# A change to a kernel

A Trainium2 kernel in raw Bass for eight cores. Each change is traced through the code before it is run; then its result is given, and at the end why.

## The inputs

From the reference program:

~~~python
D_MODEL = 1024
BATCH = 8
SEQ = 2048
DEPTH = 1
DEC_BATCH = 128
DEC_SEQ = 8
PAST_LEN = 16384
POOL_WINDOWS = (2, 4, 8, 16)
N_POOL_GROUPS = len(POOL_WINDOWS)
POOL_GROUP = D_MODEL // 8
D_POOL = N_POOL_GROUPS * POOL_GROUP
POOL_BUF = max(POOL_WINDOWS) - 1
HEAD_DIM = 128
D_HGRN = D_MODEL
N_HEADS = D_HGRN // HEAD_DIM
CHUNK = 64
D_FF = ((8 * D_MODEL // 3 + 255) // 256) * 256
D_IN = D_POOL + 4 * D_HGRN + 2 * D_MODEL
ALPHA = (2.0 * DEPTH) ** 0.25
BETA = (8.0 * DEPTH) ** -0.25
LN_EPS = 1e-5
RMS_EPS = 1e-6
def setup_inputs(seed: int = 0) -> dict:
    key = jax.random.key(seed)
    ks = jax.random.split(key, 24)
    nrm = lambda k, shape, s: jax.random.normal(k, shape, jnp.float32) * s
    Dl = DEPTH
    return {
        "x_prompt": nrm(ks[0], (BATCH, SEQ, D_MODEL), 1.0),
        "x_sample": nrm(ks[1], (DEC_BATCH, DEC_SEQ, D_MODEL), 1.0),
        "state_pool": nrm(ks[2], (Dl, DEC_BATCH, POOL_BUF, D_POOL), 1.0),
        "state_hgrn": nrm(ks[3], (Dl, DEC_BATCH, N_HEADS, HEAD_DIM, HEAD_DIM), 0.5),
        "c_prompt": nrm(ks[4], (BATCH, D_MODEL), 1.0),
        "c_sample": nrm(ks[5], (DEC_BATCH, D_MODEL), 1.0),
        "w_ada": nrm(ks[6], (Dl, D_MODEL, 6 * D_MODEL), 0.5 * D_MODEL ** -0.5),
        "b_ada": nrm(ks[7], (Dl, 6 * D_MODEL), 0.01),
        "w_in": nrm(ks[8], (Dl, D_MODEL, D_IN), D_MODEL ** -0.5),
        "w_pool_grp": nrm(ks[9], (Dl, N_POOL_GROUPS, POOL_GROUP, POOL_GROUP), POOL_GROUP ** -0.5),
        "pool_scale": 1.0 + nrm(ks[10], (Dl, D_POOL), 0.1),
        "lb_logits": nrm(ks[11], (Dl + 1, D_HGRN), 0.1),
        "hgrn_norm_w": 1.0 + nrm(ks[12], (Dl, D_HGRN), 0.1),
        "w_a": nrm(ks[13], (Dl, D_POOL, D_MODEL), BETA * D_POOL ** -0.5),
        "w_b": nrm(ks[14], (Dl, D_HGRN, D_MODEL), BETA * D_HGRN ** -0.5),
        "w_out": nrm(ks[15], (Dl, D_MODEL, D_MODEL), BETA * D_MODEL ** -0.5),
        "ln1_g": 1.0 + nrm(ks[16], (Dl, D_MODEL), 0.1),
        "ln1_b": nrm(ks[17], (Dl, D_MODEL), 0.01),
        "w_gate": nrm(ks[18], (Dl, D_MODEL, D_FF), D_MODEL ** -0.5),
        "w_up": nrm(ks[19], (Dl, D_MODEL, D_FF), D_MODEL ** -0.5),
        "w_down": nrm(ks[20], (Dl, D_FF, D_MODEL), BETA * D_FF ** -0.5),
        "ln2_g": 1.0 + nrm(ks[21], (Dl, D_MODEL), 0.1),
        "ln2_b": nrm(ks[22], (Dl, D_MODEL), 0.01),
    }
~~~

## The kernel

This version passes the check below. Parts that the changes do not touch are left out, as marked.

~~~python
import numpy as np
from contextlib import ExitStack
import concourse.bass as bass
import concourse.mybir as mybir
from concourse.bass_utils import run_bass_kernel_spmd
F32 = mybir.dt.float32
BF16 = mybir.dt.bfloat16
I32 = mybir.dt.int32
AF = mybir.ActivationFunctionType
ALU = mybir.AluOpType
ALPHA = 2.0 ** 0.25
LN_EPS = 1e-5
# ... lines 13 to 15 left out
NT = 2176
NWB = 6
NSTG = 3
NCONS = 1104
TILES = [(0, 512), (512, 512), (1024, 512), (1536, 512), (2048, 128)]
def build_nc():
    nc = bass.Bass("TRN2", target_bir_lowering=False)
    din = lambda n, s: nc.dram_tensor(n, list(s), F32, kind="ExternalInput").ap()
    dout = lambda n, s: nc.dram_tensor(n, list(s), F32, kind="ExternalOutput").ap()
# ... lines 25 to 37 left out
    d_spT = din("spT", [128, 4, 16, 15])
    d_shg = din("shg", [16, 8, 128, 128])
    o_yT = dout("yT", [128, 8, NT])
    o_zpp = dout("zpp", [128, 4, 15])
# ... lines 42 to 46 left out
    with es:
        ARENA_F = 53200
        arena = es.enter_context(nc.sbuf_tensor("arena", [128, ARENA_F], F32))
        apos = [0]
        def carve_at(off, nel, dt):
            nb = nel * (2 if dt == BF16 else 4)
            assert off % 4 == 0 and off + nb <= ARENA_F * 4, "arena overflow"
            a = arena[:, off // 4:(off + nb + 3) // 4]
            return a.bitcast(BF16)[:, :nel] if dt == BF16 else a
        def carve(nel, dt):
            off = apos[0]
            apos[0] += (nel * (2 if dt == BF16 else 4) + 63) // 64 * 64
            return carve_at(off, nel, dt)
        v3 = lambda a, n0: a.rearrange("p (a b) -> p a b", a=n0)
        s3 = lambda a: a.rearrange("p (a b) -> p a b", a=16)
        CONS = carve(NCONS, F32)
        SMALL = carve(64, F32)
# ... lines 64 to 71 left out
        WPG = v3(carve(512, BF16), 4)
        Z32 = carve(128, F32)
# ... lines 74 to 76 left out
        WBF = [carve(2048, BF16) for _ in range(NWB)]
# ... lines 78 to 81 left out
        UT = v3(carve(8 * NT, BF16), 8)
        HT = UT
        yhg_off = apos[0]
        YHG = v3(carve(8 * NT, BF16), 8)
# ... lines 86 to 106 left out
        SBF = [v3(carve(8 * 128, BF16), 8) for _ in range(3)]
        NHP = [carve(128, F32) for _ in range(2)]
        RS = [carve(17, F32) for _ in range(2)]
# ... lines 110 to 112 left out
        RSB = [v3(carve(36, BF16), 2) for _ in range(2)]
        h_end = apos[0]
        XIN = [v3(carve_at(yhg_off + i * 16384, 4096, F32), 8) for i in range(2)]
        WPGS = carve_at(yhg_off, 512, F32)
        apos[0] = g_off
# ... lines 118 to 136 stand in the diff
        TS1 = carve_at(x2_off + 12288 + 8192, 1024, F32)
        late_off = yhg_off + 64 * 1024
        AT, S_off = [], late_off + 12 * 1024
        for u in range(22):
            row = []
            for ti in range(4):
                if u >= 6:
                    off = yhg_off + (16 * ti + u - 6) * 1024
                elif u >= 4:
                    off = late_off + (4 + 2 * ti + u - 4) * 1024
                elif ti == 3:
# ... lines 148 to 157 left out
        WD = [carve_at(x2_off + 12288 + i * 2816, 1408, BF16) for i in range(4)]
# ... lines 159 to 168 left out
        INVC = v3(CONS[:, 400:464], 4)
        E64, E8 = CONS[:, 464:976], CONS[:, 976:1104]
        PSC = SMALL[:, 0:4]
# ... lines 172 to 174 left out
        PS = [es.enter_context(nc.psum_tensor("PS%d" % i, [128, 512], F32)) for i in range(8)]
# ... lines 176 to 179 left out
        units, UI = [], {}
# ... lines 181 to 212 left out
        wslot = lambda w: WBF[w % NWB] if w < wd0 else WD[w - wd0]
        HJ = [(h, t) for h in range(8) for t in range(5)]
        NJ = len(HJ)
# ... lines 216 to 232 left out
        def ring(kind, i, sem, v):
            RI[(kind, i)] = len(RO)
            RO.append((kind, i))
            RC.append((sem, v))
# ... lines 237 to 241 left out
        for it in range(NJ + LAGY + 1):
# ... lines 243 to 249 left out
            if 0 <= it - LAGY < NJ:
                ring("rb", it - LAGY, "y", it - LAGY + 1)
            if it < NJ and it % 5 == 4:
# ... lines 253 to 255 left out
        freed = {}
        for i in range(24):
            freed[UI[("ada", i)]] = ("mod", i + 1)
        for h in range(8):
            freed[UI[("q", h)]] = ("pg", 5 * h + 5)
# ... lines 261 to 269 stand in the diff
        FO += [(u, ti) for u in (2, 3) for ti in range(3)] + [(u, 3) for u in range(4)] + [(u, 4) for u in range(4)]
        FSTEP = {}
        for f, o in enumerate((19, 22, 27, 30, 40, 40, 41, 42, 43, 44, 45, 46, 47, 48, 49, 50)):
            FSTEP.setdefault(o, []).append(f)
# ... lines 274 to 277 left out
        FPREV, before = [], {}
        for f in range(110):
            FPREV.append(before.get(FSET[f]))
            before[FSET[f]] = f
            freed[UI[("gu", FO[f][0])]] = ("ff", 2 * f + 2)
        names = ["cst", "sml", "ctl", "bad", "wpl", "setup", "sct", "wpgc", "co", "mod", "modt", "modx", "cast", "xi0", "xi1", "u", "us",
                 "pf", "pq", "pg", "pv", "ktt", "att", "kv", "po", "rs", "rb",
# ... lines 285 to 291 stand in the diff
        s = {n: es.enter_context(nc.semaphore(n)) for n in names}
        LAGS = {0: (3, 6, 4, 7), 1: (1, 3, 2, 4)}
        def ln_steps(which, kind):
            lp, lb, ls, lq = LAGS[which]
            at = {}
            for ti in range(5):
                if kind == "pair":
                    for k in range(8):
                        at.setdefault(8 * ti + k + lp, []).append(("pair", ti, k))
                    at.setdefault(8 * ti + 7 + lb, []).append(("bcast", ti, 0))
                if kind == "dve":
# ... lines 303 to 313 left out
        def _(e):
            def unit_ready(w):
                e.wait_ge(s["cast"], w + 1)
# ... lines 317 to 322 left out
            def mm8(out, wv, col, act, c0, n, sem, kc=8):
                for k in range(kc):
                    i = e.matmul(out, lhsT=wv[:, k, col:col + 128], rhs=act[:, k, c0:c0 + n], start=k == 0, stop=k == kc - 1)
                i.then_inc(sem, 1)
            def mods(i):
# ... lines 328 to 330 left out
                bk = rbank("mod", i)
# ... lines 332 to 335 left out
            def scores(i):
# ... lines 337 to 339 left out
                if i:
                    e.wait_ge(s["kc"], i)
# ... lines 342 to 354 left out
            def states(i):
                h, t = HJ[i]
                e.wait_ge(s["kc"], i + 1)
                e.wait_ge(s["vt"], i + 1)
                if i:
                    e.wait_ge(s["st"], ST0[i])
                    if h:
                        e.wait_ge(s["sa"], 4 * h)
# ... lines 363 to 366 left out
                else:
                    e.wait_ge(s["vx"], h + 1)
                    for g in range(4):
                        if g >= 2:
                            e.wait_ge(s["sa"], 4 * h + g - 1)
                        e.matmul(PS[5 + g % 2][:, :], lhsT=KTT[g * 32:(g + 1) * 32, 0, :], rhs=VX[g * 32:(g + 1) * 32, :, :],
                                 start=True, stop=True).then_inc(s["kv"], 1)
            def outs(i):
# ... lines 375 to 377 left out
                if i:
                    e.wait_ge(s["t1"], i)
                    e.wait_ge(s["os"], i)
# ... lines 381 to 397 left out
            def sums(i):
                nt = TILES[HJ[i][1]][1] // 128
                e.wait_ge(s["os"], i + 1)
# ... lines 401 to 405 left out
            def spread(i):
                h, t = HJ[i]
                nt = TILES[t][1] // 128
                bk = rbank("rb", i)
                e.wait_ge(s["nv"], 15 * (h + 1))
                for ti in range(nt):
# ... lines 412 to 417 stand in the diff
                mods(i)
            def decay_in(i):
                h, t = HJ[i]
                c0, n = TILES[t]
                bk = rbank("f", i)
                unit_ready(UI[("q", h)])
                if h == 0:
                    e.wait_ge(s["u"], t + 1)
                mm8(bk[:, :n], v3(wslot(UI[("q", h)]), 8), 128, UT, c0, n, s["pf"])
            decay_in(0)
            for it in range(NJ + LAGY + 1):
# ... lines 429 to 440 left out
                if i < NJ:
                    bk = rbank("g", i)
# ... lines 443 to 446 left out
                if i < NJ:
                    bk = rbank("v", i)
                    for ti in range(n // 128):
                        for k in range(8):
                            m = e.matmul(bk[:, ti * 128:(ti + 1) * 128], lhsT=UT[:, k, c0 + ti * 128:c0 + (ti + 1) * 128], rhs=vo[:, k, 0:128], start=k == 0, stop=k == 7)
                    m.then_inc(s["pv"], 1)
                if 0 <= it - 2 < NJ:
                    sums(it - 2)
                if 0 <= it - LAGY < NJ:
                    spread(it - LAGY)
# ... lines 457 to 496 stand in the diff
                if kind == "pair":
                    m = 8 * c + k
                    ring_ = RBD if which else RBQ
                    if k == 0 and c:
                        e.wait_ge(s["lnv"], c)
                    for z_ in range(2):
                        e.wait_ge(s["rbq"], 2 * m + 1 + z_)
                        for tt in range(nt):
                            i = e.matmul(PS[4][:, 4 * z_ + tt:4 * z_ + tt + 1], lhsT=ring_[2 * (m % 4) + z_][:, tt * 128:(tt + 1) * 128], rhs=ONESB[:, 0:1], start=k == 0 and z_ == 0 and tt == 0, stop=k == 7 and z_ == 1 and tt == nt - 1)
# ... lines 506 to 527 left out
            e.wait_ge(s["mrg"], 40)
# ... lines 529 to 562 left out
        def _(e):
            done = [0]
            def cast_to(w1):
                while done[0] <= min(w1, NU - 1):
                    w = done[0]
                    done[0] += 1
                    nel = units[w][1]
                    e.wait_ge(s["stg%d" % stg_slot[w]], 16 * stg_cnt[w])
                    if NWB <= w < wd0:
                        sem, v = freed[w - NWB]
                        e.wait_ge(s[sem], v)
                    if w >= wd0 + 4:
                        e.wait_ge(s["ff"], 220)
                    e.activation(out=wslot(w)[:, :nel], in_=STG[stg_slot[w]][:, :nel], func=AF.Copy).then_inc(s["cast"], 1)
            def copy_kt(i):
# ... lines 578 to 582 left out
                e.activation(out=KTT[:, :nt, :], in_=pkb[:, :nt, :], func=AF.Copy).then_inc(s["kc"], 1)
            def squares(i):
# ... lines 585 to 588 left out
                e.activation(out=OSQ[:, :n], in_=PS[7][:, :n], func=AF.Square).then_inc(s["os"], 1)
            def state_copies(i):
                h, t = HJ[i]
                if t < 4:
                    for z_ in range(2):
                        e.wait_ge(s["st"], ST0[i] + 4 * z_ + 4)
                        if i >= 2:
                            e.wait_ge(s["po"], i - 1)
                        e.activation(out=SBF[NP[i] % 3][:, 4 * z_:4 * z_ + 4, :], in_=SH[:, 4 * z_:4 * z_ + 4, :], func=AF.Copy).then_inc(s["sb"], 1)
                    if t == 3:
                        if h >= 2:
                            e.wait_ge(s["nps"], 16 * (h - 1))
                        e.activation(out=NHP[h % 2], in_=SH[:, 7, :], func=AF.Identity, scale=C1[:, h:h + 1]).then_inc(s["np"], 1)
            e.wait_ge(s["wpl"], 16)
            e.activation(out=WPG, in_=v3(WPGS, 4), func=AF.Copy).then_inc(s["wpgc"], 1)
# ... lines 604 to 606 left out
            e.activation(out=TMP8, in_=TMP8, func=AF.Tanh, scale=0.5).then_inc(s["sct"], 1)
# ... lines 608 to 610 left out
            def decay_f(i):
# ... lines 612 to 616 left out
                e.activation(out=FA[i % 2][:, :n], in_=PS[RI[("f", i)] % NRING][:, :n], func=AF.Tanh, scale=0.5).then_inc(s["th"], 1)
# ... lines 618 to 620 left out
                e.activation(out=FF[i % 2][:, :n], in_=FA[i % 2][:, :n], func=AF.Identity, scale=C1[:, h:h + 1], bias=C0[:, h:h + 1]).then_inc(s["fa"], 1)
            decay_f(0)
            for it in range(NJ + 2):
# ... lines 624 to 646 left out
                if i < NJ:
# ... lines 648 to 652 left out
                    e.activation(out=VT[i % 3][:, :n // 128, :], in_=v3(PS[RI[("v", i)] % NRING][:, :n], n // 128), func=AF.Copy, scale=-1.0).then_inc(s["vt"], 1)
                    if t == 3:
                        e.wait_ge(s["s0l"], 16 * (h + 1))
                        if h:
                            e.wait_ge(s["po"], 5 * h)
# ... lines 658 to 694 stand in the diff
                X = XD[ti] if which else XR[ti % 3]
                if kind == "pair":
                    m = 8 * c + k
                    ring_ = RBD if which else RBQ
# ... lines 699 to 701 left out
                    e.activation(out=ring_[2 * (m % 4)][:, :n], in_=X[:, k, :n], func=AF.Copy).then_inc(s["rbq"], 1)
# ... lines 703 to 705 left out
                for kk in (2 * k, 2 * k + 1):
                    if which:
                        e.activation(out=X[:, kk, :n], in_=X[:, kk, :n], func=AF.Identity, scale=LG2[:, kk:kk + 1], bias=LB2[:, kk:kk + 1]).then_inc(s["yl"], 1)
                    elif ti < 4:
                        e.activation(out=HT[:, kk, TILES[ti][0]:TILES[ti][0] + n], in_=X[:, kk, :n], func=AF.Identity, scale=GS[:, kk:kk + 1], bias=BS[:, kk:kk + 1]).then_inc(s["ht"], 1)
            def gate(f):
                n = TILES[FO[f][1]][1]
                e.wait_ge(s["ff"], 2 * f + 1)
                if f >= 2:
# ... lines 715 to 721 stand in the diff
                for part in steps.get(o, []):
                    ln_part(0, part)
                if o in (2, 4):
                    cast_to(UI[("gu", o // 2 - 1)])
                if o == 39:
                    cast_to(UI[("gu", 3)])
                if o in (41, 43):
                    cast_to(UI[("gu", o // 2 - 16)])
# ... lines 730 to 744 left out
        def _(e):
            TT = lambda out, in0, in1, op: e.tensor_tensor(out=out, in0=in0, in1=in1, op=op)
            STT = lambda out, in0, sc, in1, op0, op1: e.scalar_tensor_tensor(out=out, in0=in0, scalar=sc, in1=in1, op0=op0, op1=op1)
# ... lines 748 to 752 left out
            def seq(i):
                i.then_inc(s["dv"], 1)
                nseq[0] += 1
            def seq_wait():
                e.wait_ge(s["dv"], nseq[0])
            def mods(i):
                e.wait_ge(s["mod"], i + 1)
                TT(MODT[:, 2 * i:2 * i + 2, :], v3(PS[RI[("mod", i)] % NRING][:, 0:34], 2), BADAT[:, 2 * i:2 * i + 2].unsqueeze(2).to_broadcast([128, 2, 17]), ALU.add).then_inc(s["modt"], 1)
            def phase1(t):
# ... lines 762 to 768 left out
                else:
                    xs = X[:, :, 0:128]
                    seq(TT(x8(xs), x8(xs), mrow8(8), ALU.mult))
                    seq_wait()
                    TT(x8(UT[:, :, c0:c0 + n]), x8(xs), mrow8(0), ALU.add).then_inc(s["u"], 1)
            def mask(i):
# ... lines 775 to 781 left out
                TT(AM[i % 2][:, :nt, :], v3(PS[3][:, :n], nt), MK.unsqueeze(1).to_broadcast([128, nt, 128]), ALU.mult).then_inc(s["am"], 1)
            def decay(i):
# ... lines 784 to 789 left out
                if i >= 2:
                    e.wait_ge(s["st"], ST0[i - 1])
# ... lines 792 to 804 left out
                STT(QD[i % 3][:, :n], QS[i % 2][:, :n], C1[:, h:h + 1], P[:, :n], ALU.mult, ALU.mult).then_inc(s["qd"], 1)
# ... lines 806 to 808 left out
                STT(KT[i % 2][:, :n], FA[i % 2][:, :n], -1.0, RR[:, :n], ALU.add, ALU.mult).then_inc(s["kt"], 1)
                if t == 4:
                    if h:
                        e.wait_ge(s["po"], i - 4)
                    TT(QX, QS[i % 2][:, :n], P[:, :n], ALU.mult).then_inc(s["qx"], 1)
            def states(i):
                h, t = HJ[i]
                if t < 4:
                    e.wait_ge(s["kv"], KV0[i] + 8)
                    for c in range(8):
                        if ST0[i] + c:
                            e.wait_ge(s["st"], ST0[i] + c)
# ... lines 821 to 825 left out
                        STT(SH[:, c, :], src, PP[i % 2][:, c * 64 + 63:c * 64 + 64], PS[5 + c % 2][:, (c // 2) * 128:(c // 2 + 1) * 128], ALU.mult, ALU.add).then_inc(s["st"], 1)
                        next(root[0], None)
                else:
                    for g in range(4):
                        e.wait_ge(s["kv"], KV0[i] + g + 1)
                        e.wait_ge(s["s0p"], h + 1)
                        STT(S0[:, g * 4:(g + 1) * 4, :], v3(PS[5 + g % 2][:, :], 4), C1[:, h:h + 1], S0[:, g * 4:(g + 1) * 4, :], ALU.mult, ALU.add).then_inc(s["sa"], 1)
            def gated(i):
                h, t = HJ[i]
                c0, n = TILES[t]
                e.wait_ge(s["os"], i + 1)
                e.wait_ge(s["sg"], i + 1)
                STT(T1[h % 2][:, c0:c0 + n], PS[7][:, :n], NW2[:, h:h + 1], SG[i % 3][:, :n], ALU.mult, ALU.mult).then_inc(s["t1"], 1)
            def row_sums(i):
# ... lines 840 to 842 left out
                TS(RS[h % 2][:, 4 * t:4 * t + nt], PS[4][:, 256:256 + nt], 128.0 * RMS_EPS, None, ALU.add).then_inc(s["rsc"], 1)
            def rsqrt_head(h):
# ... lines 845 to 850 left out
                TS(RY.bitcast(I32), RY.bitcast(I32), -1, 0x5f3759df, ALU.mult, ALU.add).then_inc(nw, 1)
# ... lines 852 to 855 left out
                for _ in range(3):
                    e.wait_ge(nw, v)
                    TT(RT, RY, RY, ALU.mult).then_inc(nw, 1)
                    yield
                    e.wait_ge(nw, v + 1)
                    TT(RT, RT, RH, ALU.mult).then_inc(nw, 1)
                    yield
                    e.wait_ge(nw, v + 2)
                    STT(RY, RT, 1.5, RY, ALU.add, ALU.mult).then_inc(nw, 1)
# ... lines 865 to 872 left out
                TT(RT, RY, B[:, 0, 0:17], ALU.subtract).then_inc(nw, 1)
# ... lines 874 to 877 left out
            def normed(i):
# ... lines 879 to 882 left out
                TT(YHG[:, h, c0:c0 + n], T1[h % 2][:, c0:c0 + n], PS[RI[("rb", i)] % NRING][:, :n], ALU.mult).then_inc(s["y"], 1)
# ... lines 884 to 888 left out
            e.memset(Z32, 0.0).then_inc(s["setup"], 1)
# ... lines 890 to 893 left out
            TT(TMP8, SMALL[:, 4:12], SMALL[:, 12:20], ALU.subtract).then_inc(s["co"], 1)
            e.wait_ge(s["sct"], 2)
            TS(C0, TMP8, 0.25, 0.75, ALU.mult, ALU.add).then_inc(s["co"], 1)
            TS(C1, TMP8, -0.25, 0.25, ALU.mult, ALU.add).then_inc(s["co"], 1)
# ... lines 898 to 902 left out
            TS(MODT[:, 8:16, :], MODT[:, 8:16, :], 1.0, None, ALU.add).then_inc(s["modx"], 1)
# ... lines 904 to 931 left out
            TS(MODT[:, 32:40, :], MODT[:, 32:40, :], 1.0, None, ALU.add).then_inc(s["modx"], 1)
# ... lines 933 to 936 left out
            TT(gcol(GS), gcol(LG1), MODT[:, 32:40, 0:1], ALU.mult).then_inc(s["modx"], 1)
            seq(TT(gcol(BS), gcol(LB1), MODT[:, 32:40, 0:1], ALU.mult))
            seq_wait()
            TT(gcol(BS), gcol(BS), MODT[:, 24:32, 0:1], ALU.add).then_inc(s["modx"], 1)
            e.wait_ge(s["y"], NJ)
            e.wait_ge(s["sb"], SB0[NJ])
# ... lines 943 to 995 stand in the diff
                nt = n // 128
                X = XD[ti] if which else XR[ti % 3]
                mean, rstd = LNC[:, 0:nt], LNC[:, 4:4 + nt]
                msq, var, hx, lo = [LNC[:, 8 + 8 * a_:8 + 8 * a_ + nt] for a_ in range(4)]
                if kind == "small":
                    e.wait_ge(s["lns"], 8 * c + 8)
                    seq(TS(mean, PS[4][:, 0:nt], 1.0 / 1024, None, ALU.mult))
                    seq_wait()
                    seq(TT(msq, mean, mean, ALU.mult))
                    seq_wait()
                    STT(var, PS[4][:, 4:4 + nt], 1.0 / 1024, msq, ALU.mult, ALU.subtract).then_inc(s["lnv"], 1)
                    e.wait_ge(s["lnv"], c + 1)
                    seq(TS(var, var, EPS2, None, ALU.add))
                    seq_wait()
                    seq(TS(rstd.bitcast(I32), var.bitcast(I32), 1, None, ALU.arith_shift_right))
                    seq_wait()
                    seq(TS(rstd.bitcast(I32), rstd.bitcast(I32), -1, 0x5f3759df, ALU.mult, ALU.add))
                    seq(TS(hx, var, -0.5, None, ALU.mult))
                    for _ in range(3):
                        seq_wait()
                        seq(TT(msq, rstd, rstd, ALU.mult))
                        seq_wait()
                        seq(TT(msq, msq, hx, ALU.mult))
                        seq_wait()
                        seq(STT(rstd, msq, 1.5, rstd, ALU.add, ALU.mult))
                    seq_wait()
# ... lines 1022 to 1025 left out
                    seq_wait()
                    seq(TT(L, V, SPL[:, 0, :], ALU.subtract))
                    seq_wait()
                    seq(e.tensor_copy(out=SPL[:, 1, :], in_=L))
                    seq_wait()
                    seq(TT(L, L, SPL[:, 1, :], ALU.subtract))
                    seq_wait()
# ... lines 1033 to 1037 left out
                TT(xs, xs, PS[6][:, :n].unsqueeze(1).to_broadcast([128, 2, n]), ALU.subtract).then_inc(s["lnm"], 1)
                e.wait_ge(s["lnm"], 4 * c + q + 1)
                TT(xs, xs, PS[7][:, :n].unsqueeze(1).to_broadcast([128, 2, n]), ALU.mult).then_inc(s["lnx"], 1)
                if which == 0 and ti == 4 and q == 3:
# ... lines 1042 to 1045 left out
                    seq_wait()
                    TT(x8(HT[:, :, 2048:2176]), x8(T8), mrow8(24), ALU.add).then_inc(s["ht"], 8)
            def evict(which, o):
# ... lines 1049 to 1058 left out
                if ti < 4:
                    STT(X[:, j, :n], PS[o % (4 if which else 2)][:, :n], mcol(pk + j), X[:, j, :n], ALU.mult, ALU.add).then_inc(sem, 1)
                else:
# ... lines 1062 to 1065 left out
                    seq_wait()
                    TT(X[:, j, :n], t_, X[:, j, :n], ALU.add).then_inc(sem, 1)
            LNTS = Z32
            e.wait_ge(s["modx"], 6)
            e.wait_ge(s["mrg"], 40)
            def gate_mul(f):
# ... lines 1072 to 1075 left out
                TT(AT[u][ti], TF[f % 2][:, :n], PS[2 * FSET[f] + 1][:, :n], ALU.mult).then_inc(s["at"], 1)
# ... lines 1077 to 1095 left out
        def _(e):
            for i in range(NJ):
# ... lines 1098 to 1115 left out
                else:
                    if t < 2:
                        w = UI[("ada", 8 + 2 * h + t)]
                    else:
                        w = UI[("qv"[t - 2], h + 1)] if h < 7 else UI[("pool", t - 2)]
                    sem, v = freed[w - NWB]
                    e.wait_ge(s["stg%d" % stg_slot[w]], 16 * stg_cnt[w])
# ... lines 1123 to 1132 stand in the diff
                for k in range(8):
                    e.wait_ge(s["lnx"], 4 * ti + k // 2 + 1)
                    if ti < 4:
                        e.wait_ge(s["ht"], 8 * ti + k + 1)
                    e.tensor_scalar(out=X[:, k, :n], in0=X[:, k, :n], scalar1=LG1[:, k:k + 1], scalar2=LB1[:, k:k + 1], op0=ALU.mult, op1=ALU.add).then_inc(s["xa"], 1)
        @block.sync
        def _(e):
            issued = [0]
            def load_to(w1):
                while issued[0] <= min(w1, NU - 1):
                    w = issued[0]
                    issued[0] += 1
                    src, nel = units[w]
                    if last_in[w] is not None:
                        e.wait_ge(s["cast"], last_in[w] + 1)
                    e.dma_start(out=STG[stg_slot[w]][:, :nel], in_=src).then_inc(s["stg%d" % stg_slot[w]], 16)
# ... lines 1149 to 1153 left out
            def head_out(h):
                e.wait_ge(s["np"], h + 1)
                e.dma_start(out=o_nhp[h], in_=NHP[h % 2]).then_inc(s["nps"], 16)
                e.wait_ge(s["sa"], 4 * h + 4)
                e.dma_start(out=o_nhs[:, h].rearrange("n k v -> k n v"), in_=S0).then_inc(s["s0s"], 16)
# ... lines 1159 to 1171 left out
            for h in range(8):
                if h:
                    head_out(h - 1)
                    e.wait_ge(s["s0s"], 16 * h)
                else:
                    load_xin(4)
                e.dma_start(out=S0, in_=d_shg[:, h].rearrange("n k v -> k n v")).then_inc(s["s0l"], 16)
                load_to(UI[("q", h + 2)] if h < 6 else (UI[("pool", 0)] if h == 6 else UI[("ma", 0)]))
# ... lines 1180 to 1191 stand in the diff
                e.dma_start(out=XR[ti % 3][:, :, 0:n], in_=d_xT[:, :, c0:c0 + n]).then_inc(s["xr%d" % (ti % 3)], 16)
            def spill(ti):
                c0, n = TILES[ti]
# ... lines 1195 to 1198 left out
            e.wait_ge(s["mg"], 160)
# ... lines 1200 to 1228 left out
            e.wait_ge(s["s0s"], 16 * 8)
            e.wait_ge(s["zpo"], 64)
            e.wait_ge(s["zso"], 64)
# ... lines 1232 to 1238 left out
def prep_inputs(x_prompt, x_sample, state_pool, state_hgrn, c_prompt, c_sample,
# ... lines 1240 to 1245 left out
    w_pool_grp, pool_scale, lb_logits, hgrn_norm_w = f(w_pool_grp)[0], f(pool_scale)[0], f(lb_logits), f(hgrn_norm_w)[0]
# ... lines 1247 to 1283 left out
    for g in range(4):
        wdw = 2 << g
# ... lines 1286 to 1328 left out
~~~

## The check

Each version is built for the chip and then run in the instruction-level simulator with its race detector on. The run must end, and the outputs must be finite and agree with the reference within bounds. A version can fail by a data race, a semaphore race, a deadlock, NaN or inf, wrong values, a read of memory that it has not written, or a refusal by the build. The simulator fills memory that was never written with NaN and refuses most reads of bytes that still belong to an earlier tile. The race detector takes semaphore waits and drains, with what follows from them, as order. Queue order serves between TensorE's matmuls and transposes, except in the row-tile case below; on another engine it does not order a compute instruction's write after an earlier compute instruction's read, whatever the distance. It also counts as data races, when nothing orders them, two engines on one PSUM bank and 32-partition quadrant, reads included; two matmuls from different row tiles of one tiling mode into one bank and quadrant; and two Pool instructions in which different Q7 cores both read or both write the same 16 partitions, the cores being counted from each operand's start partition. A wait on an engine's compute instruction covers its earlier compute instructions. Most reads of SBUF or PSUM bytes last written under another tensor's name are refused, padding included.

## Change 1, to the kernel above

~~~diff
--- before.py
+++ after.py
@@ -118,19 +118,18 @@
         YPOOL = v3(carve(4 * NT, BF16), 4)
         mrg_off = apos[0]
         MRG = v3(carve(8 * NT, BF16), 8)
-        PA, PB = [carve_at(mrg_off + i * 8448, 2064, F32) for i in range(2)]
+        TB = [carve_at(mrg_off + (4 + 2 * j) * 2 * NT, NT, F32) for j in range(2)]
         m_off = apos[0]
-        ZP = [carve(2064, F32) for _ in range(2)]
-        MT = [carve(NT, BF16) for _ in range(2)]
+        TA = [carve(512, F32) for _ in range(4)]
+        tm_off = apos[0]
+        ZP = [carve(528, F32) for _ in range(3)]
+        PA, PB = [carve(528, F32) for _ in range(2)]
+        MT = [carve(512, BF16) for _ in range(4)]
         ZPS = [v3(carve(16 * 24, F32), 16) for _ in range(2)]
-        PAS = v3(carve_at(mrg_off + 2 * 8448, 16 * 24, F32), 16)
-        PBS = v3(carve_at(mrg_off + 2 * 8448 + 1536, 16 * 24, F32), 16)
-        T16 = carve_at(mrg_off + 2 * 8448 + 3072, 16, F32)
+        PAS, PBS = [v3(carve(16 * 24, F32), 16) for _ in range(2)]
+        T16 = carve(16, F32)
         m_end = apos[0]
-        apos[0] = m_off
-        TA = [carve(512, F32) for _ in range(4)]
-        TM = [carve(512, F32) for _ in range(2)]
-        m_end = max(m_end, apos[0])
+        TM = [carve_at(tm_off + i * 2048, 512, F32) for i in range(4)]
         x2_off = mrg_off + 34816
         XR = [v3(carve_at(yhg_off, 4096, F32), 8), v3(carve_at(yhg_off + 16384, 4096, F32), 8), v3(carve_at(g_off, 4096, F32), 8)]
         RBQ = [carve_at(x2_off + 12288 + i * 1024, 512, BF16) for i in range(8)]
@@ -261,9 +260,24 @@
             freed[UI[("v", h)]] = ("pv", 5 * h + 5)
         for i in range(2):
             freed[UI[("pool", i)]] = ("z", 10 * (i + 1))
-        for j in range(8):
-            freed[UI[("ma", j)]] = ("mg", 4 * 5 * (j + 1))
-            freed[UI[("mb", j)]] = ("mg", 4 * 5 * (j + 1))
+        HQ = [("b", j, ti) for j in range(2) for ti in range(5)] + [("a", j, ti) for j in range(2) for ti in range(5)]
+        HQ += [(ab, j, ti) for j in range(2, 8) for ti in range(5) for ab in "ab"]
+        HX = {key: x for x, key in enumerate(HQ)}
+        HPAIR = [[(0, 1), (2, 7)][x % 2] for x in range(10)] + [[(0, 1), (2, 3), (4, 5), (6, 7)][x % 4] for x in range(10, 80)]
+        for x, (ab, j, ti) in enumerate(HQ):
+            freed[UI[("m" + ab, j)]] = ("mg", 2 * x + 2)
+        zb = [("z", q) for q in range(8)] + [("h", 0), ("z", 8), ("z", 9), ("z", 10), ("h", 1), ("z", 11), ("z", 12), ("h", 2), ("z", 13)]
+        zb += [("z", 14), ("z", 15), ("h", 3), ("z", 16), ("h", 4), ("z", 17), ("h", 5), ("z", 18), ("z", 19)] + [("h", x) for x in range(6, 10)]
+        ZB, ypos = [], {zb.index(("z", min(19, y + 4 + y // 10))): y for y in range(13)}
+        ypos.update({zb.index(("z", 19)): 13, zb.index(("h", 6)): 14, zb.index(("h", 7)): 16, zb.index(("h", 8)): 17, zb.index(("h", 9)): 19})
+        yn = 0
+        for k, st in enumerate(zb):
+            ZB.append(st)
+            while k in ypos and yn <= ypos[k]:
+                ZB.append(("y", yn))
+                yn += 1
+        assert yn == 20
+        NZD = 4
         for u in range(4):
             freed[UI[("wo", u)]] = ("out", 40)
         FO = [(u, ti) for ti in range(2) for u in range(2)] + [(0, 2), (1, 2)]
@@ -285,7 +299,7 @@
                  "th", "fa", "qs", "kc", "sg", "os", "vt", "sb", "s0b", "np",
                  "pp", "rr", "rp", "kt", "qd", "qx", "am", "st", "sa", "t1", "nv", "y", "rsc",
                  "q2", "vx", "s0p", "s0l", "s0s", "nps",
-                 "z", "zc", "za", "mt", "yp", "ypa", "zs", "zsl", "zpo", "zso", "dv",
+                 "z", "zc", "za", "mt", "yp", "ypa", "zs", "zsl0", "zsl1", "zpo", "zso", "dv",
                  "mg", "ta", "tm", "mrg", "out", "xo", "rbq", "lns", "lnv", "lnc", "lnb", "lnm", "lnx", "ht", "xa", "xsp",
                  "xr0", "xr1", "xr2", "ff", "fs", "at", "dn", "xd", "xl0", "xl1", "xl2", "xl3", "xl4", "yl", "yst"]
         names += ["stg%d" % i for i in range(NSTG)]
@@ -412,6 +426,36 @@
                     for q in range(2):
                         m = e.matmul(bk[:, ti * 128:(ti + 1) * 128], lhsT=RSB[h % 2][:, q, 4 * t + ti:4 * t + ti + 1].to_broadcast([128, 128]), rhs=IDB, start=q == 0, stop=q == 1)
                 m.then_inc(s["rb"], 1)
+            def pool_in(q):
+                g, (c0, n) = q // 5, TILES[q % 5]
+                w = UI[("pool", g // 2)]
+                unit_ready(w)
+                if q < 2:
+                    e.wait_ge(s["sa"], 32)
+                else:
+                    e.wait_ge(s["za"], q - 1)
+                mm8(PS[5 + q % 2][:, :n], v3(wslot(w), 8), (g % 2) * 128, UT, c0, n, s["z"])
+            def pool_out(y):
+                g, (c0, n) = y // 5, TILES[y % 5]
+                e.wait_ge(s["mt"], y + 1)
+                if y >= 2:
+                    e.wait_ge(s["ypa"], y - 1)
+                e.matmul(PS[3 + y % 2][:, :n], lhsT=WPG[:, g, :], rhs=MT[y % 4][:, :n], start=True, stop=True).then_inc(s["yp"], 1)
+            def half(x):
+                ab, j, ti = HQ[x]
+                c0, n = TILES[ti]
+                bp, bg = HPAIR[x]
+                before = [y for y in range(x) if set(HPAIR[y]) & {bp, bg}]
+                if before:
+                    e.wait_ge(s["tm"], before[-1] + 1)
+                unit_ready(UI[("m" + ab, j)])
+                u = wslot(UI[("m" + ab, j)])
+                if ab == "a":
+                    mm8(PS[bp][:, :n], v3(u[:, 0:512], 4), 0, YPOOL, c0, n, s["mg"], kc=4)
+                    mm8(PS[bg][:, :n], v3(u[:, 512:1536], 8), 0, UT, c0, n, s["mg"])
+                else:
+                    mm8(PS[bp][:, :n], v3(u[:, 0:1024], 8), 0, YHG, c0, n, s["mg"])
+                    mm8(PS[bg][:, :n], v3(u[:, 1024:2048], 8), 0, UT, c0, n, s["mg"])
             e.wait_ge(s["setup"], 5)
             e.wait_ge(s["sct"], 1)
             for i in range(8):
@@ -457,40 +501,22 @@
                 if i < NJ and t == 4:
                     mods(8 + 2 * h)
                     mods(9 + 2 * h)
-            e.wait_ge(s["y"], NJ)
+                if NJ + 2 <= it < NJ + 2 + NZD:
+                    pool_in(it - NJ - 2)
             e.wait_ge(s["modt"], 24)
-            def mix(g):
-                for ti, (c0, n) in enumerate(TILES):
-                    y = 5 * g + ti
-                    e.wait_ge(s["mt"], y + 1)
-                    if y >= 4:
-                        e.wait_ge(s["ypa"], y - 3)
-                    e.matmul(PS[4 + y % 4][:, :n], lhsT=WPG[:, g, :], rhs=MT[g % 2][:, c0:c0 + n], start=True, stop=True).then_inc(s["yp"], 1)
-            for g in range(4):
-                w = UI[("pool", g // 2)]
-                unit_ready(w)
-                pw = v3(wslot(w), 8)
-                for ti, (c0, n) in enumerate(TILES):
-                    q = 5 * g + ti
-                    if q >= 4:
-                        e.wait_ge(s["za"], q - 3)
-                    mm8(PS[q % 4][:, :n], pw, (g % 2) * 128, UT, c0, n, s["z"])
-                if g:
-                    mix(g - 1)
-            mix(3)
+            for kind, x in ZB:
+                if kind == "z" and x >= NZD:
+                    pool_in(x)
+                elif kind == "y":
+                    pool_out(x)
+                elif kind == "h":
+                    if x == 0:
+                        e.wait_ge(s["y"], NJ)
+                    half(x)
             e.wait_ge(s["za"], 20)
             e.wait_ge(s["ypa"], 20)
-            for m in range(40):
-                j, (c0, n) = m // 5, TILES[m % 5]
-                bk = 4 * (m % 2)
-                if m >= 2:
-                    e.wait_ge(s["tm"], 2 * m - 2)
-                unit_ready(UI[("mb", j)])
-                ua, ub = wslot(UI[("ma", j)]), wslot(UI[("mb", j)])
-                mm8(PS[bk][:, :n], v3(ua[:, 0:512], 4), 0, YPOOL, c0, n, s["mg"], kc=4)
-                mm8(PS[bk + 1][:, :n], v3(ua[:, 512:1536], 8), 0, UT, c0, n, s["mg"])
-                mm8(PS[bk + 2][:, :n], v3(ub[:, 0:1024], 8), 0, YHG, c0, n, s["mg"])
-                mm8(PS[bk + 3][:, :n], v3(ub[:, 1024:2048], 8), 0, UT, c0, n, s["mg"])
+            for x in range(10, 80):
+                half(x)
             def ln_part(which, part):
                 kind, ti, k = part
                 c, nt = 5 * which + ti, TILES[ti][1] // 128
@@ -658,37 +684,53 @@
                         e.activation(out=S0B, in_=S0, func=AF.Copy).then_inc(s["s0b"], 1)
             done[0] = UI[("ma", 0)]
             e.wait_ge(s["cast"], UI[("ma", 0)])
-            cast_to(UI[("mb", 0)])
-            for g in range(4):
-                for ti, (c0, n) in enumerate(TILES):
-                    q = 5 * g + ti
+            cast_to(UI[("ma", 0)])
+            def pool_evict(q):
+                g, ti = q // 5, q % 5
+                n = TILES[ti][1]
+                zi = 4 * g + ti
+                if ti < 4:
+                    if zi >= 3:
+                        e.wait_ge(s["mt"], 5 * ((zi - 3) // 4) + (zi - 3) % 4 + 1)
+                        if zi % 4 == 2:
+                            e.wait_ge(s["zpo"], 16 * ((zi - 3) // 4 + 1))
+                    hist = ZP[(zi - 1) % 3][:, 512:528] if ti else Z32[:, 0:16]
+                    if ti:
+                        e.wait_ge(s["za"], q)
+                    e.activation(out=ZP[zi % 3][:, 0:16], in_=hist, func=AF.Copy).then_inc(s["zc"], 1)
                     e.wait_ge(s["z"], q + 1)
-                    if ti < 4:
-                        if ti == 0:
-                            e.wait_ge(s["zc"], g + 1)
-                        e.activation(out=ZP[g % 2][:, 16 + c0:16 + c0 + n], in_=PS[q % 4][:, :n], func=AF.Copy).then_inc(s["za"], 1)
-                    else:
-                        e.wait_ge(s["zsl"], 16 * (g + 1))
-                        e.activation(out=ZPS[g % 2][:, :, 16:24], in_=s3(PS[q % 4][:, 0:128]), func=AF.Copy).then_inc(s["za"], 1)
-                for gg in ([g - 1] if g else []) + ([3] if g == 3 else []):
-                    for ti, (c0, n) in enumerate(TILES):
-                        y = 5 * gg + ti
-                        e.wait_ge(s["yp"], y + 1)
-                        e.activation(out=YPOOL[:, gg, c0:c0 + n], in_=PS[4 + y % 4][:, :n], func=AF.Identity, scale=PSC[:, gg:gg + 1]).then_inc(s["ypa"], 1)
-            e.wait_ge(s["mt"], 20)
-            e.wait_ge(s["zpo"], 64)
-            e.wait_ge(s["zso"], 64)
-            e.wait_ge(s["yp"], 20)
-            for m in range(40):
-                j, (c0, n) = m // 5, TILES[m % 5]
-                bk = 4 * (m % 2)
-                for z_ in range(2):
-                    e.wait_ge(s["mg"], 4 * m + 2 + 2 * z_)
-                    if m >= 2:
-                        e.wait_ge(s["tm"], 2 * (m - 2) + 1 + z_)
-                    e.activation(out=TA[2 * (m % 2) + z_][:, :n], in_=PS[bk + 1 + 2 * z_][:, :n], func=AF.Tanh, scale=0.5).then_inc(s["ta"], 1)
-                if m % 5 in (1, 3):
-                    cast_to(UI[("ma" if m % 5 == 1 else "mb", j + 1)] if j < 7 else UI[("wo", 1 + 2 * (m % 5 == 3))])
+                    e.activation(out=ZP[zi % 3][:, 16:16 + n], in_=PS[5 + q % 2][:, :n], func=AF.Copy).then_inc(s["za"], 1)
+                else:
+                    e.wait_ge(s["z"], q + 1)
+                    e.wait_ge(s["zsl%d" % (g % 2)], 16 * (g // 2 + 1))
+                    e.activation(out=ZPS[g % 2][:, :, 16:24], in_=s3(PS[5 + q % 2][:, 0:128]), func=AF.Copy).then_inc(s["za"], 1)
+            def pool_scale(y):
+                g, (c0, n) = y // 5, TILES[y % 5]
+                e.wait_ge(s["yp"], y + 1)
+                e.activation(out=YPOOL[:, g, c0:c0 + n], in_=PS[3 + y % 2][:, :n], func=AF.Identity, scale=PSC[:, g:g + 1]).then_inc(s["ypa"], 1)
+            def half(x):
+                n = TILES[HQ[x][2]][1]
+                e.wait_ge(s["mg"], 2 * x + 2)
+                if x >= 4:
+                    e.wait_ge(s["tm"], x - 3)
+                e.activation(out=TA[x % 4][:, :n], in_=PS[HPAIR[x][1]][:, :n], func=AF.Tanh, scale=0.5).then_inc(s["ta"], 1)
+            e.wait_ge(s["os"], NJ)
+            for k, (kind, x) in enumerate(ZB):
+                if kind == "z":
+                    pool_evict(x)
+                    if x in (2, 4, 6):
+                        cast_to(UI[("mb", 0)] + x // 2 - 1)
+                elif kind == "y":
+                    pool_scale(x)
+                else:
+                    half(x)
+            for x in range(10, 80):
+                half(x)
+                ab, j, ti = HQ[x]
+                if x in (11, 13):
+                    cast_to(UI[("ma", 2)] + (x == 13))
+                if j >= 2 and ab == "a" and ti in (1, 3):
+                    cast_to(UI[("ma" if ti == 1 else "mb", j + 1)] if j < 7 else UI[("wo", 1 + 2 * (ti == 3))])
             def ln_part(which, part):
                 kind, ti, k = part
                 c, n = 5 * which + ti, TILES[ti][1]
@@ -715,7 +757,6 @@
                     e.wait_ge(s["at"], f - 1)
                 e.activation(out=TF[f % 2][:, :n], in_=PS[2 * FSET[f]][:, :n], func=AF.Silu).then_inc(s["fs"], 1)
             e.wait_ge(s["mrg"], 40)
-            e.wait_ge(s["mg"], 160)
             e.wait_ge(s["modx"], 6)
             steps = ln_steps(0, "act")
             for o in range(51):
@@ -943,53 +984,64 @@
             e.wait_ge(s["np"], 8)
             e.wait_ge(s["nps"], 16 * 8)
             e.wait_ge(s["s0s"], 16 * 8)
-            for g in range(4):
+            for i in range(2):
+                e.memset(ZPS[i], 0.0).then_inc(s["zs"], 1)
+            def pool_windows(y):
+                g, ti = y // 5, y % 5
+                n = TILES[ti][1]
                 wdw = 2 << g
-                Z, ZS = ZP[g % 2], ZPS[g % 2]
-                if g >= 2:
-                    e.wait_ge(s["zso"], 16 * (g - 1))
-                    e.wait_ge(s["zpo"], 16 * (g - 1))
-                    e.wait_ge(s["mt"], 5 * (g - 1))
-                e.memset(ZS, 0.0).then_inc(s["zs"], 1)
-                e.memset(Z[:, 0:16], 0.0).then_inc(s["zc"], 1)
-                e.wait_ge(s["za"], 5 * g + 4)
-                e.wait_ge(s["zc"], g + 1)
-                cur = Z
+                e.wait_ge(s["za"], y + 1)
+                M = MT[y % 4]
+                cur = ZPS[g % 2] if ti == 4 else ZP[(4 * g + ti) % 3]
+                Z = cur
                 for j in range(g + 1):
                     sh = 1 << j
-                    nx = PA if j % 2 == 0 else PB
-                    seq_wait()
-                    if g and j == 0:
-                        e.wait_ge(s["mt"], 5 * g)
-                    seq(TT(nx[:, 2 * sh - 1:2064], cur[:, 2 * sh - 1:2064], cur[:, sh - 1:2064 - sh], ALU.add))
+                    if ti == 4:
+                        nx = PAS if j % 2 == 0 else PBS
+                        seq_wait()
+                        seq(TT(nx[:, :, 2 * sh - 1:24], cur[:, :, 2 * sh - 1:24], cur[:, :, sh - 1:24 - sh], ALU.add))
+                    else:
+                        nx = PA if j % 2 == 0 else PB
+                        seq_wait()
+                        if j == 0 and y:
+                            e.wait_ge(s["mt"], y)
+                        seq(TT(nx[:, 2 * sh - 1:528], cur[:, 2 * sh - 1:528], cur[:, sh - 1:528 - sh], ALU.add))
                     cur = nx
                 seq_wait()
-                if g >= 2:
-                    e.wait_ge(s["yp"], 5 * (g - 1))
-                seq(STT(MT[g % 2][:, 0:2048], cur[:, 16:2064], 1.0 / wdw, Z[:, 16:2064], ALU.mult, ALU.subtract))
-                seq(TT(T16, cur[:, 16:32], INVC[:, g, :], ALU.mult))
-                seq_wait()
-                TT(MT[g % 2][:, 0:16], T16, Z[:, 16:32], ALU.subtract).then_inc(s["mt"], 4)
-                cur = ZS
-                e.wait_ge(s["za"], 5 * g + 5)
-                for j in range(g + 1):
-                    sh = 1 << j
-                    nx = PAS if j % 2 == 0 else PBS
+                if y >= 4:
+                    e.wait_ge(s["yp"], y - 3)
+                if ti == 4:
+                    STT(s3(M[:, 0:128]), cur[:, :, 16:24], 1.0 / wdw, Z[:, :, 16:24], ALU.mult, ALU.subtract).then_inc(s["mt"], 1)
+                    return
+                i = STT(M, cur[:, 16:528], 1.0 / wdw, Z[:, 16:528], ALU.mult, ALU.subtract)
+                if ti == 0:
+                    seq(i)
+                    seq(TT(T16, cur[:, 16:32], INVC[:, g, :], ALU.mult))
                     seq_wait()
-                    seq(TT(nx[:, :, 2 * sh - 1:24], cur[:, :, 2 * sh - 1:24], cur[:, :, sh - 1:24 - sh], ALU.add))
-                    cur = nx
-                seq_wait()
-                STT(s3(MT[g % 2][:, 2048:2176]), cur[:, :, 16:24], 1.0 / wdw, ZS[:, :, 16:24], ALU.mult, ALU.subtract).then_inc(s["mt"], 1)
+                    i = TT(M[:, 0:16], T16, Z[:, 16:32], ALU.subtract)
+                i.then_inc(s["mt"], 1)
+            def half(x):
+                ab, j, ti = HQ[x]
+                c0, n = TILES[ti]
+                e.wait_ge(s["ta"], x + 1)
+                e.wait_ge(s["mg"], 2 * x + 2)
+                out = TB[j][:, c0:c0 + n] if x < 10 else TM[x % 4][:, :n]
+                if 10 <= x < 20:
+                    if x >= 14:
+                        e.wait_ge(s["mrg"], x - 13)
+                elif x >= 20:
+                    e.wait_ge(s["mrg"], 8 + x - 20 if x < 24 else 10 + (x - 24) // 2 + 1)
+                STT(out, TA[x % 4][:, :n], 1.0, PS[HPAIR[x][0]][:, :n], ALU.add, ALU.mult).then_inc(s["tm"], 1)
+            for kind, x in ZB:
+                if kind == "y":
+                    continue
+                if kind == "z":
+                    pool_windows(x)
+                else:
+                    half(x)
             e.wait_ge(s["mt"], 20)
-            for m in range(40):
-                j, (c0, n) = m // 5, TILES[m % 5]
-                bk = 4 * (m % 2)
-                for z_ in range(2):
-                    e.wait_ge(s["ta"], 2 * m + 1 + z_)
-                    e.wait_ge(s["mg"], 4 * m + 1 + 2 * z_)
-                    if m:
-                        e.wait_ge(s["mrg"], m)
-                    STT(TM[z_][:, :n], TA[2 * (m % 2) + z_][:, :n], 1.0, PS[bk + 2 * z_][:, :n], ALU.add, ALU.mult).then_inc(s["tm"], 1)
+            for x in range(10, 80):
+                half(x)
             def ln_part(which, part):
                 kind, ti, q = part
                 c, n = 5 * which + ti, TILES[ti][1]
@@ -1123,10 +1175,16 @@
                     e.wait_ge(s["cast"], w)
                     e.wait_ge(s[sem], v)
                     e.tensor_copy(out=wslot(w), in_=STG[stg_slot[w]]).then_inc(s["cast"], 1)
-            for m in range(40):
-                j, (c0, n) = m // 5, TILES[m % 5]
-                e.wait_ge(s["tm"], 2 * m + 2)
-                e.tensor_tensor(out=MRG[:, j, c0:c0 + n], in0=TM[0][:, :n], in1=TM[1][:, :n], op=ALU.add).then_inc(s["mrg"], 1)
+            e.wait_ge(s["s0s"], 16 * 8)
+            for x in range(10, 80):
+                ab, j, ti = HQ[x]
+                c0, n = TILES[ti]
+                if j < 2:
+                    e.wait_ge(s["tm"], x + 1)
+                    e.tensor_tensor(out=MRG[:, j, c0:c0 + n], in0=TM[x % 4][:, :n], in1=TB[j][:, c0:c0 + n], op=ALU.add).then_inc(s["mrg"], 1)
+                elif ab == "b":
+                    e.wait_ge(s["tm"], x + 1)
+                    e.tensor_tensor(out=MRG[:, j, c0:c0 + n], in0=TM[(x - 1) % 4][:, :n], in1=TM[x % 4][:, :n], op=ALU.add).then_inc(s["mrg"], 1)
             for ti in range(5):
                 n = TILES[ti][1]
                 X = XR[ti % 3]
@@ -1180,12 +1238,21 @@
             head_out(7)
             load_to(UI[("mb", 1)])
             e.wait_ge(s["s0s"], 16 * 8)
+            def load_hist(g):
+                e.dma_start(out=ZPS[g % 2][:, :, 1:16], in_=d_spT[:, g]).then_inc(s["zsl%d" % (g % 2)], 16)
+            e.wait_ge(s["zs"], 2)
+            load_hist(0)
+            load_hist(1)
             for g in range(4):
-                e.wait_ge(s["zs"], g + 1)
-                e.dma_start(out=ZPS[g % 2][:, :, 1:16], in_=d_spT[:, g]).then_inc(s["zsl"], 16)
+                e.wait_ge(s["za"], 5 * g + 4)
+                e.dma_start(out=o_zpp[:, g, :], in_=ZP[(4 * g + 3) % 3][:, 513:528]).then_inc(s["zpo"], 16)
                 e.wait_ge(s["za"], 5 * g + 5)
-                e.dma_start(out=o_zpp[:, g, :], in_=ZP[g % 2][:, 2049:2064]).then_inc(s["zpo"], 16)
                 e.dma_start(out=o_zps[:, g], in_=ZPS[g % 2][:, :, 9:24]).then_inc(s["zso"], 16)
+                if g < 2:
+                    e.wait_ge(s["zso"], 16 * (g + 1))
+                    e.wait_ge(s["mt"], 5 * g + 5)
+                    load_hist(g + 2)
+                    load_to(UI[("mb", 1)] + g)
             load_to(UI[("gu", 1)])
             def load_xr(ti):
                 c0, n = TILES[ti]
~~~

### Trace

Step 1. Hunks in order.
- Layout: PA and PB leave MRG. TB (two F32 rows of NT) sits in MRG rows 4 to 7. TA sits at `m_off`; ZP becomes three 528-wide slots at `tm_off`, then PA, PB, MT (four), ZPS, PAS, PBS, T16. TM becomes four tiles laid over `tm_off`.
- Order lists: `HQ` (80 half steps), `HPAIR` (bank pairs), `freed` for ma/mb, `ZB` (mixed order), `NZD = 4`.
- Names: `zsl` becomes `zsl0`, `zsl1`.
- PE: `pool_in` on banks 5/6, `pool_out` on 3/4, `half` on HPAIR; the first four `pool_in` move into the head loop.
- ACT: `pool_evict`, `pool_scale`, `half`; waits on `mt` 20, `zpo` 64, `zso` 64 and `yp` 20 go. A later `mg` 160 wait goes too.
- DVE: `pool_windows` per tile, `half` into TB or TM.
- Pool: wait on `s0s`, then the MRG adds.
- SP: `load_hist`, `o_zpp` from the small ZP slots, `o_zps`.

Step 2. Byte layout of the new area, relative to `tm_off`. A 528-element F32 slot is 2112 bytes, which is 33 × 64, so ZP[0] is 0 to 2112, ZP[1] 2112 to 4224, ZP[2] 4224 to 6336, PA 6336 to 8448. TM[i] is at `i * 2048`: TM[0] 0 to 2048, TM[1] 2048 to 4096, TM[2] 4096 to 6144, TM[3] 6144 to 8192. TM therefore lies on all of ZP and most of PA. This has to be tested against every ZP reader (step 7). The old ZP to MT to ZPS run was 28288 bytes from `m_off`; the new one is 29056, a growth of 768; the total cannot be formed from the printed lines.

Step 3. Do the lists come out whole? The order is z0 to z4, y0, z5, y1, z6, y2, z7, y3, h0, z8, y4, z9, y5, z10, y6, h1, z11, y7, z12, y8, h2, z13, y9, z14, z15, y10, h3, z16, y11, h4, z17, y12, h5, z18, z19, y13, h6, y14, h7, y15, y16, h8, y17, h9, y18, y19. All 20 y appear, so the assert holds. The loop runs to NJ + LAGY. LAGY is not printed, but `spread(5h)` needs the sums of 5h+4, issued at it = 5h+6, so the passing code needs LAGY of at least 6 and z0 to z3 are all issued.

Step 4. Can the mixed order deadlock? One trip is DVE window 14, which needs `yp` 11, so y10. PE issues y10 after `pool_in(15)`, needing `za` 14, that is evict 13; y10 needs `mt` 11. No cycle. Window 16 needs y12, behind h4 (`tm` 3, from h2, earlier on DVE) and `pool_in(17)` (`za` 16). Evict 17 has zi = 14: `mt` 14, `zpo` 48; SP group 2 issues that after its group 1 waits on `mt` 10. Evict 14 needs `zsl0` 32, loaded after `mt` 5. The unit list is left out; the old and new cast calls agree with ma0, mb0, ma1, mb1, and then mb0 is cast at z2 and mb1 at z6, ahead of h0 and h5. Nothing waits in a ring.

Step 5. PSUM banks. `pool_in(0)` and `(1)` take banks 5/6 after `sa` 32, the last DVE read of them; later ones wait on `za`. `pool_out(0)` waits on `mt` 1, issued after DVE's `y` NJ. Half 4 reuses (0,1): the last x sharing them is 2, so `tm` 3, and DVE had waited on `ta` before that STT, covering ACT's read. Half 10 takes (4,5) with no earlier sharer, after `za` 20 and `ypa` 20. Half 11 takes (6,7) after `tm` 10. These are ordered.

Step 6. Early ACT writes to ZP now precede PE's `y` NJ wait, behind `os` NJ and the cast wait. Which head-phase buffers lie under `tm_off` is in left-out lines, so no verdict rests on that. ZP reuse among engines: zi = 3 waits on `mt` 1, zi = 6 on `mt` 4 and `zpo` 16, zi = 10 on `mt` 9 and `zpo` 32, zi = 14 on `mt` 14 and `zpo` 48. Each time the tail slot of groups 0, 1 and 2 is held until its DMA is done. The tail of group 3 has no following slot writer in `pool_evict`.

Step 7. Who holds the group 3 tail? SP issues `in_=ZP[(4 * g + 3) % 3][:, 513:528]`; for g = 3 this is ZP[15 % 3] = ZP[0], bytes 2052 to 2112 from `tm_off`. TM[1] is bytes 2048 to 4096, so all 60 bytes lie under TM[1]. Its first writer is DVE `half(13)`, since 13 % 4 = 1.

The waits on that path: `mt` 20 before the loop; `ta` 14; `mg` 28; for 10 ≤ x < 14 no `mrg` wait. `ta` 14 leads to ACT half 13, which waited on `mg` 28 and `tm` 10, and earlier on `zpo` 48 at most. `mg` 28 leads to PE, which waited on `za` 20, `ypa` 20, `tm` and casts. The casts before half 13 end with ma2 at x = 11, whose load SP issues after group 1.

None waits on `zpo` 64. The diff removes ACT's `e.wait_ge(s["zpo"], 64)`, and the only other one shown is SP's closing wait. The DMA itself starts after `za` 19, and its completion is not ordered before the STT by anything. The Trainium skill's page on DMA says that the completion semaphore is the ordering a kernel author has, so SP's issue order does not help.

Step 8. Other readers under TM: ACT's history copies and DVE's windows are covered by `ta` and `mt` 20. ZPS lies beyond TM, so the missing `zso` 64 does no harm there; ZPS reload waits on `zso`.

Step 9. TB and MRG. Pool reads TB[0] at x = 10 to 14 and later writes MRG row 4. DVE's `mrg` waits for x ≥ 20, then `tm`, order that write. TM reuse: x = 14 waits on `mrg` 1, matching x = 10; x = 24 waits on `mrg` 11, matching the j = 2 tile 0 add. These agree.

Step 10. Weighing. The one fault on printed lines is the `o_zpp` read of ZP[0] for group 3 against DVE's write of TM[1] at half 13, unordered whatever the timing. The DMA will probably have landed long before, so values would be right, but the detector goes by order. Nothing found stops the run before it. The forecast is a data race; the remaining doubt is in the unseen layout.

Verdict before the run: it fails with a data race (chance of passing: 6 in 100).

### Result

The version failed with a data race.

~~~text
RaceCondition: Single-core race (core 0)
WRITE(arena) without proper synchronization with prior op READ(arena) that updates zpo to 64, but this WRITE only waited on zpo >= 48. The prior op is SDMA packets on HWDGE queue of SP (qSPDynamicHW) engines 0,1,2,3,4,5,6,7,8,9,10,11,12,13,14,15 (#83 on engine 0).
Prior Instruction I-17625 :  SP DMACopy out=[dt.float32@zpp_set+45:[[60, 128], [1, 15]]] in=[dt.float32@arena_set+48241:[[53200, 128], [1, 15]]] queue=qSPDynamicHW mode=Copy oob_is_err=True cce_op=AluOpType.bypass single_packet=False ant_dge_precooked=True  update:S[zpo]+=16
Current Instruction I-15498 : DVE TensorScalarPtr out=[dt.float32@arena_set+48240:[[53200, 128], [1, 512]]] in=[dt.float32@arena_set+46192:[[53200, 128], [1, 512]], 1, dt.float32@PS2_set:[[512, 128], [1, 512]]] op0=AluOpType.add reverse0=False op1=AluOpType.mult reverse1=False apply_transpose=False is_tensor_scalar_addr=False is_scalar_tensor_tensor=True is_tensor_tensor_scan=False negate_second_output=False  update:S[tm]++1
~~~

## Trying a fix

Step 7 found it: the SP read of `arena` column 48241 is the group 3 `o_zpp`; the DVE write from column 48240 is `half(13)` into TM[1], holding only `zpo` 48 of 64. `zso` 64 was dropped too; the patch puts both waits on DVE.

~~~diff
--- before.py
+++ after.py
@@ -1041,4 +1041,6 @@
                     half(x)
             e.wait_ge(s["mt"], 20)
+            e.wait_ge(s["zpo"], 64)
+            e.wait_ge(s["zso"], 64)
             for x in range(10, 80):
                 half(x)
~~~

Both output streams complete before DVE `half(10)`, so every TM write follows them, and `tm` and `mrg` carry that order to Pool and ACT. SP reaches both counts from `za` 20, `mt` 10 and loads that need nothing from half 10 on, so no cycle should arise. The casts behind those loads rest partly on the left-out unit list. A second fault in the merge or the layer norm could still have been hidden; the printed counts there agree. Chance of passing: 85 in 100.

The patched version passed the check.

The pass confirms that the `zpo` 64 wait cures the race in the simulator; the patched version was not run on a chip. The message asks for `zpo` alone, but it reports one race only. The printed offsets show the overlap: `x2_off` equals `m_off`, and from there `ZPS` is bytes 22848 to 25920, `TS1` 20480 to 24576 and `WD[3]` 20736 to 23552. The cast into `WD` is printed and waits on no `zso`; the writers of `TS1` are left out, and left-out lines could hold another wait. These offsets do not show that `zso` 64 is needed. Both waits stand earlier than they must: the first write over the group 3 tail is `half(13)`.

## Why change 1 failed

The rule, that a DMA's full completion count is what orders later accesses to its bytes, comes from the Trainium skill's DMA page. Before the change ACT waited for `zpo` 64 ahead of each `ta` increment, so each `TM` write came after the DMAs. A chip could overwrite the tail before it is read and output wrong history; no run on a chip tested this.

The trace in hindsight. The forecast was right, and by the true cause. Step 7 decided it, and its arithmetic holds. Step 6 left open what lies under `tm_off` in the head phase, since those lines are left out; step 2 left the space total open, step 3 inferred `LAGY`, and step 4 took the order of the units from the cast calls. The patched version, which differs by two waits, passed, so none of these broke the run in the simulator. Step 8 tested `ZPS` against `TM` alone: it passed over `TS1` and `WD[3]`, which also lie on `ZPS`, with no wait for `zso` 64 on the printed lines before the cast into `WD[3]`. The patch waits for `zso` 64 as well, so its pass does not show whether that was a second race.

To carry over. When a change lays one group of tiles over another and removes waits, list every DMA that reads or writes the old tiles and check that each compute engine's new write to the same bytes is ordered after that DMA by semaphore waits and drains, with what follows from them (a wait, by itself or through others, for that DMA's full semaphore count serves), the last trip included. Do this for every tile laid over the old ones, not only for the tiles that moved.
